# A change to a kernel

A Trainium2 kernel in raw Bass. Each change is traced through the code before it is run; then its result is given, and at the end why.

## The inputs

From the reference program:

~~~python
D_MODEL = 1024
BATCH = 1
SEQ = 1024
DEPTH = 2
GRID_W = 64
CTX_LEN = 256
HEAD_DIM = 64
BLOCK = 128
WINDOW = 128
ATTN_SCALE = HEAD_DIM ** -0.5
ROPE_THETA = 10000.0
AXIS_FREQS = HEAD_DIM // 4
A_HEADS = 4
A_KV_HEADS = 2
B_HEADS = 4
B_KV_HEADS = 2
C_HEADS = 8
C_HEAD_DIM = 64
C_INNER = C_HEADS * C_HEAD_DIM
C_GROUPS = 2
C_STATE = 128
C_CONV = 5
C_CHUNK = 128
C_CONV_CH = C_INNER + 2 * C_GROUPS * C_STATE
MIX_WIDTH = (A_HEADS + B_HEADS) * HEAD_DIM + C_INNER
PROJ_SIZES = (A_HEADS * HEAD_DIM, A_KV_HEADS * HEAD_DIM, A_KV_HEADS * HEAD_DIM,
              B_HEADS * HEAD_DIM, B_KV_HEADS * HEAD_DIM, B_KV_HEADS * HEAD_DIM,
              C_INNER, C_CONV_CH, 2 * C_HEADS)
IN_COLS = sum(PROJ_SIZES)
D_FF = -(-8 * D_MODEL // (3 * 256)) * 256
DEEPNORM_ALPHA = (2 * DEPTH) ** 0.25
DEEPNORM_BETA = (8 * DEPTH) ** -0.25
LN_EPS = 1e-5
RMS_EPS = 1e-6
F32 = jnp.float32
kernel_name = 'hybrid_hymba_dit_prefix_block'
_drawn_inputs = setup_inputs
def setup_inputs(seed: int = 0) -> dict:
    key = jax.random.key(seed)
    ks = jax.random.split(key, 23)
    nrm = lambda k, shape, scale: jax.random.normal(k, shape, F32) * scale
    dt0 = jnp.exp(jax.random.uniform(ks[13], (DEPTH, 2, C_HEADS), F32, math.log(1e-3), math.log(1e-1)))
    return {
        'x': nrm(ks[0], (BATCH, SEQ, D_MODEL), 1.0),
        'c': nrm(ks[1], (BATCH, D_MODEL), 1.0),
        'ctx': nrm(ks[2], (BATCH, CTX_LEN, D_MODEL), 1.0),
        'c_ctx': nrm(ks[3], (D_MODEL,), 1.0),
        'w_ada': nrm(ks[4], (DEPTH, D_MODEL, 6 * D_MODEL), 0.5 * D_MODEL ** -0.5),
        'b_ada': nrm(ks[5], (DEPTH, 6 * D_MODEL), 0.01),
        'w_in': nrm(ks[6], (DEPTH, D_MODEL, IN_COLS), D_MODEL ** -0.5),
        'sink': nrm(ks[7], (DEPTH, A_HEADS), 0.5),
        'q_gain': 1.0 + nrm(ks[8], (DEPTH, HEAD_DIM), 0.02),
        'k_gain': 1.0 + nrm(ks[9], (DEPTH, HEAD_DIM), 0.02),
        'conv_w': nrm(ks[10], (DEPTH, C_CONV, C_CONV_CH), C_CONV ** -0.5),
        'conv_b': nrm(ks[11], (DEPTH, C_CONV_CH), 0.01),
        'a_log': jnp.log(jax.random.uniform(ks[12], (DEPTH, 2, C_HEADS), F32, 1.0, 16.0)),
        'dt_bias': dt0 + jnp.log(-jnp.expm1(-dt0)),
        'd_skip': 1.0 + nrm(ks[14], (DEPTH, C_HEADS), 0.02),
        'gnorm_w': 1.0 + nrm(ks[15], (DEPTH, C_INNER), 0.02),
        'w_out': nrm(ks[16], (DEPTH, MIX_WIDTH, D_MODEL), DEEPNORM_BETA * MIX_WIDTH ** -0.5),
        'ln1_g': 1.0 + nrm(ks[17], (DEPTH, D_MODEL), 0.02),
        'ln1_b': nrm(ks[18], (DEPTH, D_MODEL), 0.01),
        'ln2_g': 1.0 + nrm(ks[19], (DEPTH, D_MODEL), 0.02),
        'ln2_b': nrm(ks[20], (DEPTH, D_MODEL), 0.01),
        'w_gu': nrm(ks[21], (DEPTH, D_MODEL, 2 * D_FF), D_MODEL ** -0.5),
        'w_down': nrm(ks[22], (DEPTH, D_FF, D_MODEL), DEEPNORM_BETA * D_FF ** -0.5),
    }
def setup_inputs(seed=0):
    import zlib
    import numpy as np
    out = dict(_drawn_inputs(seed))
    spreads = {}
    factors = {'ctx': 8.0,
     'c_ctx': 4.588,
     'b_ada': 8.0,
     'sink': 64.0,
     'q_gain': 8.0,
     'k_gain': 8.0,
     'conv_b': 8.0,
     'd_skip': 35.859,
     'gnorm_w': 30.076,
     'ln1_b': 4.07,
     'ln2_b': 4.028}
    for name, (base, spread) in spreads.items():
        noise = np.random.default_rng([zlib.crc32(name.encode()), seed]).standard_normal(out[name].shape)
        drawn = base * np.exp(spread * noise) if base else spread * noise
        out[name] = __import__('jax').numpy.asarray(drawn.astype(out[name].dtype))
    for name, factor in factors.items():
        out[name] = (out[name] * factor).astype(out[name].dtype)
    return out
~~~

## The kernel

This version passes the check below. Parts that the changes do not touch are left out, as marked.

~~~python
from contextlib import ExitStack
import numpy as np
import concourse.bass as bass
from concourse import mybir
ALU = mybir.AluOpType
ACT = mybir.ActivationFunctionType
AX = mybir.AxisListType
F32 = mybir.dt.float32
F32R = mybir.dt.float32r
P = 128
D = 1024
SEQ = 1024
CTX = 256
TOK = SEQ + CTX
# ... lines 15 to 32 left out
CHUNKS = ((0, 512), (512, 512), (SEQ, CTX))
# ... lines 34 to 93 left out
        self.hi = at("h_hi", [P, KT, TOK], F32R, kb=0)
        self.lo = at("h_lo", [P, KT, TOK], F32R, kb=40)
# ... lines 96 to 110 left out
        self.ps = ctx.enter_context(nc.psum_tensor("ps", [P, 8 * 512], F32))
# ... lines 112 to 118 left out
    def sem(self, name):
        self.stage_sems.append(self.nc.alloc_semaphore(name))
        return self.stage_sems[-1]
# ... lines 122 to 127 left out
    def bank(self, b, n=512):
        return self.ps[:, 512 * b:512 * b + n]
# ... lines 130 to 135 left out
        self.tiles_in, self.ada = tiles_in, ada
# ... lines 137 to 139 left out
def raw(t):
    return t.bitcast(F32)
def three_pass(pe, out, w_hi, w_lo, h_hi, h_lo, first, last):
    pe.matmul(out, w_hi, h_hi, start=first, stop=False)
    pe.matmul(out, w_hi, h_lo, start=False, stop=False)
    return pe.matmul(out, w_lo, h_hi, start=False, stop=last)
class At:
    def __init__(self, n, par, kind, i, j, half, m2):
        self.n, self.par, self.kind, self.i, self.j, self.half, self.m2 = n, par, kind, i, j, half, m2
    def number(self, c):
        return self.m2 if c == 2 else self.n
def over(eng, segments, chunks_of, body, start=0):
# ... lines 152 to 165 left out
class Modulation:
    SLOTS = 4
    def __init__(self, pl, l, first, end, scale_tiles, conditions=2, product_kb=144):
        self.conditions = conditions
        self.pl, self.l, self.first, self.end, self.scale_tiles = pl, l, first, end, scale_tiles
# ... lines 171 to 181 left out
        pl, a = self.pl, self.pl.a
# ... lines 183 to 191 left out
    def silu(self, act):
        act.wait_ge(self.cond_in, 16)
        act.activation(self.cond[:, :, :], self.cond[:, :, :], ACT.Silu).then_inc(self.cond_ready, 1)
# ... lines 195 to 208 left out
        pl, begin = self.pl, self.first if begin is None else begin
# ... lines 210 to 233 left out
def first_inputs(pl):
    a = pl.a
    ada = Modulation(pl, 0, SH1, SC2, SC2)
# ... lines 237 to 239 left out
    consts_in, spilled, plus_one, biased, scaled, rounded, kept, rest = (pl.sem(f"open_{x}") for x in (
# ... lines 241 to 286 left out
    def scalar(act, between):
        ada.silu(act)
        for k in range(KT):
            act.wait_ge(biased, k + 1)
            act.wait_ge(x_in[k], 16)
            if k >= 3:
                act.wait_ge(rest, k - 2)
            for (t0, t1), who in (((0, SEQ), 0), ((SEQ, TOK), 1)):
                act.activation(tmp[k % 3][:, t0:t1], pl.x[:, k, t0:t1], ACT.Identity,
                               bias=pl.mod[:, SH1 + k, who:who + 1],
                               scale=pl.mod[:, SC1 + k, who:who + 1]).then_inc(scaled, 1)
            act.wait_ge(scaled, 2 * k + 2)
            act.activation(pl.hi[:, k, :], tmp[k % 3][:, :], ACT.Copy).then_inc(rounded, 1)
            act.activation(pl.x[:, k, :], pl.x[:, k, :], ACT.Copy, scale=ALPHA).then_inc(kept, 1)
            act.wait_ge(kept, k + 1)
            act.dma_start(pl.x_dram[:, k, :], pl.x[:, k, :]).then_inc(spilled, 16)
            if k == 0:
                between()
        act.wait_ge(spilled, KT * 16)
    return Lead({c: [(rest, KT)] for c in range(3)}, lambda pe: None, scalar, vector, sync=sync, tiles_in=rest,
                ada=ada)
class Ring:
    def __init__(self, pl, tag, raw_kb=(167, 171), hi_kb=(175, 179), lo_kb=(183, 187)):
        self.raw = [pl.at(f"wraw{tag}{s}", [P, D], F32, kb=raw_kb[s]) for s in range(2)]
        self.hi = [pl.at(f"whi{tag}{s}", [P, KT, P], F32R, kb=hi_kb[s]) for s in range(2)]
        self.lo = [pl.at(f"wlo{tag}{s}", [P, KT, P], F32R, kb=lo_kb[s]) for s in range(2)]
        self.one = pl.small[:, 2:3].broadcast_to([P, D])
        self.loaded = [pl.sem(f"w_loaded{tag}{s}") for s in range(2)]
        self.rounded = pl.sem(f"w_rounded{tag}")
# ... lines 316 to 330 left out
        hi = self.hi[n % 2][:, :, :].rearrange("p k n -> p (k n)")
# ... lines 332 to 334 left out
        hi, lo = (t[at.par][:, :, :].rearrange("p k n -> p (k n)") for t in (self.hi, self.lo))
        pool.wait_ge(self.rounded, at.n + 1)
        pool.tensor_tensor(lo, self.raw[at.par][:, :], raw(hi), ALU.subtract).then_inc(self.ready, 1)
    def split(self, pool, at, done):
        w, hi, lo = self.raw[at.par][:, :], self.hi[at.par], self.lo[at.par]
        hi, lo = (t[:, :, :].rearrange("p k n -> p (k n)") for t in (hi, lo))
# ... lines 341 to 345 left out
def multiply_block(pl, pe, ring, at, chunks, full, taken, ready=None, order=ORDER):
# ... lines 347 to 377 left out
        self.pl, self.l, self.last, self.lead = pl, l, last, lead
# ... lines 379 to 389 left out
        self.ada = lead.ada
# ... lines 391 to 394 left out
        return (0, 1) if self.last and kind in ("q0", "q1") else ORDER
# ... lines 396 to 402 left out
        pl = self.pl
# ... lines 404 to 408 left out
        pl, ada, begun = self.pl, self.ada, self.begun
# ... lines 410 to 428 left out
        pl = self.pl
# ... lines 430 to 460 left out
        t0, tn = CHUNKS[c]
# ... lines 462 to 464 left out
    def evictions(self, act, before=None):
# ... lines 466 to 475 left out
    def scalar(self, act):
        self.open_banks(act)
        self.lead.scalar(act, lambda: self.ring.round_first(act))
        self.evictions(act)
    def sums(self, dve):
        ada = self.ada
# ... lines 482 to 767 left out
def attend(pl, l, last):
# ... lines 769 to 841 left out
        def scores(self, t0=0, n=None):
# ... lines 843 to 859 left out
    def turned_part(w, g, rest):
        first, end = groups[w.kind][g]
        return turned[w.par][:, first:end, rest, :]
    def turned_source(w, g):
        first, end = groups[w.kind][g]
        return pl.bank(w.turned_bank(g), (end - first) * P).rearrange("p (t q) -> p t q", q=P)
    with nc.Block() as block:
# ... lines 867 to 905 left out
        def _(pe):
# ... lines 907 to 935 left out
            def transposes(w, g):
                first, end = groups[w.kind][g]
# ... lines 938 to 943 left out
            def values(w, g):
                first, end = groups[w.kind][g]
# ... lines 946 to 1060 left out
        def _(act):
# ... lines 1062 to 1080 left out
            def turned_copy(w, g):
                act.wait_ge(t_full, w.all + (g + 1))
                first, end = groups[w.kind][g]
# ... lines 1084 to 1102 left out
def project_ssd(pl, l, last):
# ... lines 1104 to 1140 left out
    number = {x: q for q, x in enumerate(flat)}
    through = {of: max(q for x, q in number.items() if x[0] == of) + 1 for of, _ in flat}
    parts = ((SEQ, CTX, (2,)), (0, 510, (0,)), (510, 514, (0, 1)))
    per_block = len(parts) * CONV
    ada = scan_modulation(pl, l)
# ... lines 1146 to 1326 left out
def scan(pl, l, last):
# ... lines 1328 to 1342 left out
    both = lambda name, shape, kb0, kb1: [at(f"{tag}_{name}{s}", [P, *shape], F32, kb=kb)
                                          for s, kb in enumerate((kb0, kb1))]
# ... lines 1345 to 1353 left out
    def sem(name):
        return pl.sem(f"{tag}_{name}")
# ... lines 1356 to 1373 left out
    with nc.Block() as block:
# ... lines 1375 to 1431 left out
        def _(pe):
# ... lines 1433 to 1469 left out
            def products(o):
# ... lines 1471 to 1475 left out
                cols = slice(P * c, P * (c + 1))
# ... lines 1477 to 1493 left out
            def offsets(o):
# ... lines 1495 to 1503 left out
                cols = slice(P * c, P * (c + 1))
# ... lines 1505 to 1714 left out
    def __init__(self, pl, tag, chunks, gcol, bcol, sc, sh, signals=SEMS):
        self.pl, self.chunks, self.gcol, self.bcol, self.sc, self.sh = pl, chunks, gcol, bcol, sc, sh
# ... lines 1717 to 1722 left out
        t0, tn = CHUNKS[c]
# ... lines 1724 to 1727 left out
        t0, tn = CHUNKS[c]
# ... lines 1729 to 1732 left out
        pl, g, b = self.pl, self.pl.prm[:, self.gcol:self.gcol + KT], self.pl.prm[:, self.bcol:self.bcol + KT]
# ... lines 1734 to 1782 left out
    def shift(self, act, c, between=None):
# ... lines 1784 to 1789 left out
    def residual(self, act, c, between=None):
# ... lines 1791 to 1812 left out
def first_norm(pl, l, part, chunks, signals=Norm.SEMS):
    return Norm(pl, f"n{l}{part}", chunks, LN1G, LN1B, SC2, SH2, signals)
def norm_tiles(pl):
# ... lines 1816 to 1818 left out
    pairs = {c: pl.at(f"n_x_pairs{c}", [P, KT // 2, CHUNKS[c][1]], F32, kb=kb)
# ... lines 1820 to 1824 left out
        self.raw = [pl.at(f"{tag}_wraw{s}", [P, D], F32, kb=170 + 4 * s) for s in range(2)]
        self.hi = [pl.at(f"{tag}_whi{s}", [P, D], F32R, kb=kb) for s, kb in enumerate((162, 150, 154))]
        self.lo = [pl.at(f"{tag}_wlo{s}", [P, D], F32R, kb=kb) for s, kb in enumerate((166, 178, 182))]
        self.early = [pl.at(f"{tag}_wearly{s}", [P, D], F32, kb=kb) for s, kb in enumerate((150, 158))]
def project_out(pl, l, last):
# ... lines 1830 to 1836 left out
    w_hi = [pl.at(f"{tag}_whi{s}", [P, KT, P], F32R, kb=170 + 4 * s) for s in range(2)]
    w_lo = [pl.at(f"{tag}_wlo{s}", [P, KT, P], F32R, kb=178 + 4 * s) for s in range(2)]
    flat = lambda t: t[:, :, :].rearrange("p k n -> p (k n)")
    ffn = pl.ffn
    def sem(name):
        return pl.sem(f"{tag}_{name}")
# ... lines 1843 to 1847 left out
    normed, turned, rounded, rest = ([sem(f"{x}{p}") for p in range(2)]
# ... lines 1849 to 1870 left out
    with nc.Block() as block:
# ... lines 1872 to 1900 left out
        def _(pool):
# ... lines 1902 to 1908 left out
            def split(p):
# ... lines 1910 to 2110 left out
class TailNorm:
    PAIRS = KT // 2
    ada = None
    def __init__(self, pl, l, spans, names):
        self.pl, self.l, self.spans = pl, l, spans
# ... lines 2116 to 2125 left out
        self.down_taken, self.taken_at = down_taken, taken_at
        self.act_in, self.act_all = act_in, act_all
    def tile(self, c, k, t=None):
        t0, tn = self.spans[c]
# ... lines 2130 to 2136 left out
    def pair(self, eng, c, j, signal=None):
        eng.wait_ge(self.down_taken, self.taken_at + self.order.index(c) * KT + 2 * j + 2)
        eng.tensor_tensor(self.tile(c, j, self.pl.hi_f32), self.tile(c, 2 * j), self.tile(c, 2 * j + 1), ALU.add) \
# ... lines 2140 to 2145 left out
        mm = pe.matmul(self.mean_bank(c), self.pl.c(MEAN), self.tile(c, j, self.pl.hi_f32),
                       start=(j == 0), stop=(j == self.PAIRS - 1))
# ... lines 2148 to 2162 left out
        mm = pe.matmul(self.var_bank(c), self.pl.c(MEAN), self.sq_pair(c, j), start=(j == 0),
                       stop=(j == self.PAIRS - 1))
        if j == self.PAIRS - 1:
            mm.then_inc(self.var_full[c], 1)
    def root(self, act, c):
        place, former = self.ROOTS[c]
# ... lines 2169 to 2175 left out
    def invert(self, dve, c):
        dve.wait_ge(self.rooted[c], 1)
        place = self.ROOTS[c][0]
        dve.reciprocal(self.inverse(c), self.sd[:, place:place + self.spans[c][1]]).then_inc(self.inverted[c], 1)
    def normalise(self, eng, c, k):
# ... lines 2181 to 2183 left out
        eng.tensor_tensor(self.tile(c, k), self.tile(c, k), self.inverse(c), ALU.mult).then_inc(self.normed[c], 1)
class NextNorm(TailNorm):
# ... lines 2186 to 2188 left out
    ROOTS = {0: (0, None), 1: (0, 0), 2: (0, 1)}
# ... lines 2190 to 2193 left out
        self.whole_even, self.whole_odd, self.hi_in, self.split, self.split_late = (
            {c: pl.sem(f"{tag}_{name}{c}") for c in self.order}
            for name in ("whole_even", "whole_odd", "hi_in", "split", "split_late"))
# ... lines 2197 to 2214 left out
    def lo(self, eng, c, k, signal):
        self.wait_whole(eng, c, k)
        eng.wait_ge(self.hi_in[c], k + 1)
        eng.tensor_tensor(self.tile(c, k, self.pl.lo), self.tile(c, k, self.pl.lo_f32),
# ... lines 2219 to 2264 left out
        pl, nxt = self.pl, self.next
        if c not in nxt.chunks_of("q0"):
            return
        ring, (t0, tn) = nxt.ring, CHUNKS[c]
# ... lines 2269 to 2275 left out
    def wait_split(self, pe, c, k):
        late = sum(j <= k for j in self.LATE) if c < 2 else 0
        if c < 2 and k in self.LATE:
            pe.wait_ge(self.split_late[c], late)
        else:
            pe.wait_ge(self.split[c], k + 1 - late)
# ... lines 2282 to 2310 left out
        k, t0, t1 = self.STORES[m]
# ... lines 2312 to 2332 left out
    def scalar(self, act):
        nxt = self.next
        nxt.open_banks(act)
        for c in ORDER:
            act.wait_ge(self.act_in[c], self.act_all)
        nxt.ring.round_first(act)
        for k in range(KT):
            self.square(act, 0, k)
        for k in range(3):
            self.square(act, 1, k)
        self.root(act, 0)
        for k in (3, 4):
            self.square(act, 1, k)
        act.wait_ge(self.factored, 5)
        for k in range(4):
            self.halves(act, 0, k)
        for k in (5, 6, 7):
            self.square(act, 1, k)
        for k in range(4, KT):
            self.halves(act, 0, k)
        self.root(act, 1)
        self.store(act, 0)
        for k in range(KT):
            self.square(act, 2, k)
        self.evict_first(act, 0)
        for k in range(KT):
            self.halves(act, 1, k)
        self.root(act, 2)
        act.wait_ge(nxt.full[1], 3)
        nxt.ring.round_block(act, 2)
        self.store(act, 1)
        for k in range(KT):
            self.halves(act, 2, k)
        self.evict_first(act, 1)
        nxt.evictions(act, self.before_block)
    def factors(self, dve):
        pl, g, b = self.pl, self.pl.prm[:, LN2G:LN2G + KT], self.pl.prm[:, LN2B:LN2B + KT]
# ... lines 2370 to 2384 left out
        hi, lo = (t[n][:, :, :].rearrange("p k n -> p (k n)") for t in (ring.hi, ring.lo))
# ... lines 2386 to 2433 left out
class LastNorm(TailNorm):
    NAMES = NextNorm.NAMES
    ROOTS = {0: (0, None), 1: (0, 0), 2: (256, 0)}
# ... lines 2437 to 2447 left out
        pl = self.pl
# ... lines 2449 to 2495 left out
    def scalar(self, act):
        pl = self.pl
        def out(c, k):
            act.wait_ge(self.normed[c], k + 1)
            act.activation(self.tile(c, k), self.tile(c, k), ACT.Identity, bias=pl.prm[:, LN2B + k:LN2B + k + 1],
                           scale=pl.prm[:, LN2G + k:LN2G + k + 1]).then_inc(self.x_done[c], 1)
        for k in range(KT):
            self.square(act, 0, k)
        self.root(act, 0)
        for c in (1, 2):
            for k in range(KT):
                self.square(act, c, k)
        self.root(act, 1)
        self.root(act, 2)
        for k in range(KT):
            out(1, k)
        for k in range(4):
            out(0, k)
        for k in range(KT):
            out(2, k)
# ... lines 2516 to 2523 left out
        pl = self.pl
# ... lines 2525 to 2557 left out
class LaterModulation:
# ... lines 2559 to 2561 left out
        self.pl, self.l = pl, l
# ... lines 2563 to 2581 left out
    def silu(self, act, c):
        act.wait_ge(self.cond_in, 16 * (c + 1))
        act.activation(self.cond, self.cond, ACT.Silu).then_inc(self.cond_ready, 1)
# ... lines 2585 to 2598 left out
        pl = self.pl
# ... lines 2600 to 2608 left out
        dve.wait_ge(self.biased, 3)
class SevenProducts:
# ... lines 2611 to 2617 stand in the diff
        half = self.HALF
        self.forms = [f for f in self.HOMES if not (last and f == "a21")]
        self.hi = {f: pl.at(f"{tag}_{f}_hi", [P, half, P], F32R, kb=self.HOMES[f]) for f in self.forms}
        self.lo = {f: pl.at(f"{tag}_{f}_lo", [P, half, P], F32R, kb=self.HOMES[f] + 2) for f in self.forms}
        self.t_hi = {j: pl.at(f"{tag}_t{j}_hi", [P, half, 512], F32R, kb=kb)
                     for j, kb in ((1, 112), (2, 80), (3, 96), (4, 120))}
        self.t_lo = {j: pl.at(f"{tag}_t{j}_lo", [P, half, 512], F32R, kb=kb)[:, :, :]
                     for j, kb in ((1, 128), (2, 88), (3, 104))}
        self.t_lo[4] = pl.lo[:, 0:half, 512:1024]
        self.t_sum = {j: pl.at(f"{tag}_t{j}_sum", [P, half, 512], F32, kb=kb)[:, :, :]
                      for j, kb in ((1, 128), (2, 88), (3, 104))}
# ... lines 2629 to 2632 left out
        self.t4 = pl.at(f"{tag}_t4", [P, half, 512], F32, kb=186)
        self.s2 = pl.at(f"{tag}_s2", [P, 512], F32, kb=138)
# ... lines 2635 to 2640 left out
        self.results = [r for r in ("u2", "u3", "v", "c22", "c11", "c21", "gate0", "c12", "gate_short",
                                    "gate1")
                        if short or r != "gate_short"]
        self.silus = ("silu0", "silu_short", "silu1") if short else ("silu0", "silu1")
        (self.made, self.rounded, self.formed, self.summed, self.combined, self.silued, self.a_in) = (
            pl.sem(f"{tag}_{x}") for x in ("made", "rounded", "formed", "summed", "combined", "silued", "a_in"))
# ... lines 2647 to 2653 stand in the diff
        self.quarter = {"a11": g[:, 0:n], "a12": g[:, n:2 * n], "a21": u[:, 0:n], "a22": u[:, n:2 * n]}
        self.width = SEQ if last else TOK
    def flat(self, t):
        return t[:, :, :].rearrange("p k n -> p (k n)")
    def wait_made(self, eng, m, p):
        eng.wait_ge(self.made, p * len(self.products) + self.products.index(m) + 1)
    def wait_rounded(self, eng, f, p):
        eng.wait_ge(self.rounded, p * len(self.forms) + self.forms.index(f) + 1)
    def wait_formed(self, eng, f, p):
        eng.wait_ge(self.formed, p * len(self.forms) + self.forms.index(f) + 1)
    def wait_summed(self, eng, f, p):
        eng.wait_ge(self.summed, p * len(self.sums) + self.sums.index(f) + 1)
    def wait_result(self, eng, r, p):
        eng.wait_ge(self.combined, p * len(self.results) + self.results.index(r) + 1)
    def wait_silu(self, eng, r, p):
        eng.wait_ge(self.silued, p * len(self.silus) + self.silus.index(r) + 1)
    def bank(self, p, b, n=512):
        return self.pl.bank(4 * (p % 2) + b, n)
    def wait_used(self, eng, f, p):
        if not self.last and f in ("a11", "a21", "a12", "a22"):
            return self.wait_made(eng, {"a11": "g1", "a12": "g2", "a21": "h1", "a22": "h2"}[f], p)
        self.wait_made(eng, {"a11": "m1", "s2": "m6", "s1": "m5", "s3": "m7", "a12": "m2", "a22": "m4",
                             "s4": "m3"}[f], p)
# ... lines 2677 to 2703 left out
        pl = self.pl
# ... lines 2705 to 2713 left out
    def round_t(self, act, j):
        act.wait_ge(self.t_in, j)
        if j == 1:
            act.wait_ge(self.x_out[1], 16 * 4)
        src = self.t4[:, :, :] if j == 4 else self.t_sum[j]
        act.activation(self.t_hi[j][:, :, :], src, ACT.Copy).then_inc(self.t_rounded, 1)
    def quarter_of(self, t, k, c):
        return raw(t[:, self.HALF * k:self.HALF * (k + 1), 512 * c:512 * (c + 1)])
    def t1(self, dve):
        pl, q = self.pl, self.quarter_of
        spare, out = self.t_spare[1], self.t_sum[1]
        dve.tensor_tensor(spare, q(pl.hi, 0, 1), q(pl.hi, 0, 0), ALU.subtract).then_inc(self.t_part, 1)
        dve.tensor_tensor(out, q(pl.lo, 0, 1), q(pl.lo, 0, 0), ALU.subtract).then_inc(self.t_part, 1)
        dve.wait_ge(self.t_part, 2)
        dve.tensor_tensor(out, out, spare, ALU.add).then_inc(self.t_in, 1)
    def t2(self, dve):
        pl, q = self.pl, self.quarter_of
        out = self.t_sum[2]
        dve.wait_ge(self.t_in, 1)
        dve.wait_ge(self.x_out[0], 16 * 4)
        dve.tensor_tensor(out, q(pl.hi, 1, 1), self.t_sum[1], ALU.subtract).then_inc(self.t_part, 1)
        dve.wait_ge(self.t_part, 3)
        dve.tensor_tensor(out, out, q(pl.lo, 1, 1), ALU.add).then_inc(self.t_in, 1)
    def t3(self, dve):
        pl, q = self.pl, self.quarter_of
        spare, out = self.t_spare[3], self.t_sum[3]
        dve.wait_ge(self.x_out[1], 16 * 4)
        dve.tensor_tensor(spare, q(pl.hi, 1, 1), q(pl.hi, 0, 1), ALU.subtract).then_inc(self.t_part, 1)
# ... lines 2742 to 2759 stand in the diff
        if f in self.quarter:
            (self.gate_in if f in ("a11", "a12") else self.up_in)(act, p)
            src = self.quarter[f]
            if p:
                self.wait_used(act, f, p - 1)
        elif f == "s2":
            self.wait_summed(act, f, p)
            if p:
                self.wait_used(act, f, p - 1)
            src = self.s2[:, :]
        else:
            self.wait_summed(act, f, p)
            src = self.sum_of[f]
        act.activation(self.flat(self.hi[f]), src, ACT.Copy).then_inc(self.rounded, 1)
# ... lines 2774 to 2785 left out
        dve.tensor_tensor(self.sum_of["s1"], self.quarter["a21"], self.quarter["a22"], ALU.add) \
# ... lines 2787 to 2793 left out
        dve.tensor_tensor(self.s2[:, :], self.sum_of["s1"], self.quarter["a11"], ALU.subtract) \
            .then_inc(self.summed, 1)
    def sum_s3(self, dve, p):
        if p:
            self.wait_made(dve, "m7", p - 1)
        dve.tensor_tensor(self.sum_of["s3"], self.quarter["a11"], self.quarter["a21"], ALU.subtract) \
            .then_inc(self.summed, 1)
    def sum_s4(self, dve, p):
        self.wait_summed(dve, "s2", p)
# ... lines 2803 to 2806 left out
    def tensor(self, pe, p):
        pl, half = self.pl, self.HALF
        def product(name, f, x_hi, x_lo, out, first=True, final=True):
            self.wait_formed(pe, f, p)
            for k in range(half):
                mm = three_pass(pe, out, self.hi[f][:, k, :], self.lo[f][:, k, :], x_hi[:, k, :], x_lo[:, k, :],
                                first and k == 0, final and k == half - 1)
            mm.then_inc(self.made, 1)
        def plain(k, t0, tn):
            rows = slice(half * k, half * (k + 1))
# ... lines 2817 to 2823 stand in the diff
                product(name, f, *plain(k, SEQ, CTX), self.bank(p, 3)[:, CTX * up:CTX * (up + 1)], first, final)
        if p >= 2:
            self.wait_result(pe, "c11", p - 2)
        product("m1", "a11", *plain(0, 0, 512), self.bank(p, 0), True)
# ... lines 2828 to 2830 left out
        if p >= 2:
            self.wait_result(pe, "c12", p - 2)
# ... lines 2833 to 2837 left out
        if p >= 2 and not self.last:
            self.wait_result(pe, "gate_short", p - 2)
# ... lines 2840 to 2843 left out
        if not self.last:
            self.wait_silu(pe, "silu_short", p)
# ... lines 2846 to 2848 left out
        product("m3", "s4", *plain(1, 512, 512), self.bank(p, 2), True)
    def scalar(self, act, p, between=None):
        more = p + 1 < self.COUNT
        gated = self.gated[p % 2]
        self.wait_made(act, "m1", p)
# ... lines 2854 to 2867 stand in the diff
        if more:
            self.round_form(act, "a12", p + 1)
            for f in ("a22",) if self.last else ("a21", "a22"):
                self.round_form(act, f, p + 1)
        if between is not None:
            between()
        self.wait_result(act, "c12", p)
        act.activation(self.u2[:, :], self.u2[:, :], ACT.Silu).then_inc(self.silued, 1)
        if more:
            self.round_form(act, "s4", p + 1)
    def vector(self, dve, p, between=()):
        more = p + 1 < self.COUNT
        gated = self.gated[p % 2]
        between = list(between)
# ... lines 2882 to 2921 left out
def feed_forward(pl, l, last, follow):
# ... lines 2923 to 2932 left out
    n_down = KT * len(chunks)
    act_hi = pl.at(f"{tag}_ahi", [P, 2, TOK], F32R, kb=120)
# ... lines 2935 to 2940 left out
    end = n_iter - 1
    LAST_TURN, LAST_READY = 2, 10
# ... lines 2943 to 2948 stand in the diff
    def act_source(i, f, c):
        t0, tn = CHUNKS[c]
        if (i, f) == (1, 1):
            return early_short[:, :] if c == 2 else early_act[:, t0:t0 + tn]
        return gated[f][:, t0:t0 + tn]
    def sem(name):
        return pl.sem(f"{tag}_{name}")
    loaded = [sem(f"loaded{s}") for s in range(2)]
    rounded, ready = sem("rounded"), sem("ready")
# ... lines 2958 to 2961 left out
    act_hi_in = {c: sem(f"act_hi_in{c}") for c in chunks}
# ... lines 2963 to 2968 stand in the diff
    pairs = seven.COUNT
    follow.begin(ready, LAST_READY, down_full, end * n_down + KT * len(follow.order) + 1, down_taken,
                 end * n_down + 2, act_in, end * 2 + 2)
    with nc.Block() as block:
        @block.sync
        def _(sp):
            for s in range(2, len(blocks)):
                if s >= 4:
                    sp.wait_ge(ready, s - 1)
                sp.dma_start(w.raw[s % 2][:, :], a["w_ffn"][l, 0, blocks[s]]).then_inc(loaded[s % 2], 16)
            def block_load(i, j):
                par = (j + 1) % 2
                sp.dma_start(w.raw[par][:, :], a["w_ffn"][l, i, j]).then_inc(loaded[par], 16)
            def act_load(i, f):
                sp.wait_ge(seven.act_out[f], 16 * i)
                q = 2 * (i - 1) + f
                if (i, f) == (1, 1):
                    seven.wait_used(sp, "a11", pairs - 1)
                    sp.dma_start(early_act[:, :], pl.act_dram[:, q, 0:SEQ]).then_inc(raw_act_in[f], 16)
                    if not last:
                        sp.dma_start(early_short[:, :], pl.act_dram[:, q, SEQ:TOK]).then_inc(raw_act_in[f], 16)
                    return
                if i <= 2:
                    sp.wait_ge(seven.act_out[f], 16 * (1 + pairs // 2))
                if i >= 2:
                    for c in chunks:
                        sp.wait_ge(act_in[c], (i - 1) * 2 + f + 1)
                sp.dma_start(gated[f][:, 0:whole_width], pl.act_dram[:, q, 0:whole_width]) \
                    .then_inc(raw_act_in[f], 16)
# ... lines 2998 to 3014 left out
            for p in range(pairs):
# ... lines 3016 to 3026 left out
                if p + 1 == pairs:
                    act_load(1, 0)
                    act_load(1, 1)
                    seven.wait_made(sp, "m7", pairs - 1)
# ... lines 3031 to 3034 left out
            seven.wait_made(sp, "m4", pairs - 1)
            sp.dma_start(seven.corner(pl.lo_f32), pl.corner_dram[:, 1]).then_inc(seven.corner_in, 16)
            for i in range(1, end):
                if i + 1 < end:
                    for f in range(2):
# ... lines 3040 to 3049 stand in the diff
                sp.wait_ge(gu_full[1], 9)
            sp.dma_start(seven.corner(pl.hi_f32), pl.corner_dram[:, 0]).then_inc(seven.corner_in, 16)
            for j in range(6):
                if j < 2:
                    sp.wait_ge(down_ready, 2 * (end - 2) + j + 1)
# ... lines 3055 to 3059 left out
        def _(pool):
            pool.sem_inc(ready, 2)
            one = pl.small[:, 2:3].broadcast_to([P, D])
            def split(number, par, place):
                hi, lo = w.hi[place][:, :], w.lo[place][:, :]
                pool.tensor_tensor(hi, w.raw[par][:, :], one, ALU.mult).then_inc(rounded, 1)
                pool.wait_ge(rounded, number)
                pool.tensor_tensor(lo, w.raw[par][:, :], raw(hi), ALU.subtract).then_inc(ready, 1)
# ... lines 3068 to 3074 left out
            def split_second(j):
                pool.wait_ge(loaded[(j + 1) % 2], 48 + 16 * (j // 2 + j % 2))
                if j in (1, 2):
                    pool.wait_ge(down_full, n_down + 1)
# ... lines 3079 to 3081 left out
            def split_last(j):
                past = (5 if (j + 1) % 2 == 0 else 4) + pairs + end - 1
                pool.wait_ge(loaded[(j + 1) % 2], 16 * (past + j // 2 + 1))
                if j == 0:
                    pool.wait_ge(down_full, (end - 1) * n_down + 1)
                elif j in (1, 2):
                    pool.wait_ge(down_full, end * n_down + 1)
                else:
                    pool.wait_ge(gu_full[1], LAST_TURN * 4 + {3: 2, 4: 3, 5: 4}[j])
                split(LAST_READY + j, (j + 1) % 2, slot[j])
# ... lines 3092 to 3108 stand in the diff
                for f in range(2):
                    pool.wait_ge(act_hi_in[c], i * 2 + f + 1)
                    if i == 1:
                        seven.wait_silu(pool, "silu0", pairs - 1)
                    pool.tensor_tensor(act_lo[:, f, t0:t0 + tn], act_source(i, f, c),
                                       raw(act_hi[:, f, t0:t0 + tn]), ALU.subtract).then_inc(act_in[c], 1)
            def act_rest(i, f, part, turn=None):
                for c in part:
                    t0, tn = CHUNKS[c]
                    pool.wait_ge(act_hi_in[c], i * 2 + ((f if turn is None else turn) + 1))
                    pool.tensor_tensor(act_lo[:, f, t0:t0 + tn], gated[f][:, t0:t0 + tn],
                                       raw(act_hi[:, f, t0:t0 + tn]), ALU.subtract).then_inc(act_in[c], 1)
# ... lines 3121 to 3127 left out
            split_opening(6)
            act_rest(0, 1, late, turn=0)
# ... lines 3130 to 3135 stand in the diff
                split_down(i, 0)
                if i > 1:
# ... lines 3138 to 3151 left out
        def _(pe):
# ... lines 3153 to 3169 left out
            def down(i, places, after=None):
                d = 0
                for c in chunks if after is None else after.order:
                    t0, tn = CHUNKS[c] if after is None else after.spans[c]
                    pe.wait_ge(act_in[c if after is None else after.source(c)], i * 2 + 2)
                    for n in range(KT):
# ... lines 3176 to 3182 stand in the diff
                        d += 1
                        if after is not None:
                            after.after_down(pe, c, n)
            norm.mean(pe, 1)
            for s, (j, part, place) in enumerate(opening):
# ... lines 3188 to 3201 left out
                pe.wait_ge(g_taken[c], 5)
                pe.wait_ge(u_taken[c], 5)
# ... lines 3204 to 3219 stand in the diff
            pe.wait_ge(ready, LAST_READY + 7)
            down(end, (slot[4], slot[5]), follow)
            follow.tensor(pe)
        @block.scalar
        def _(act):
            for c in chunks:
                act.sem_inc(g_taken[c], 1)
            def silu(i, f, part, turn=None):
                o = f if turn is None else turn
                for c in part:
                    t0, tn = CHUNKS[c]
                    act.wait_ge(gu_full[c], i * 4 + (2 * o + (2 if c == 1 else 1)))
                    act.activation(gated[f][:, t0:t0 + tn], pl.bank(c, tn), ACT.Silu) \
                        .then_inc(g_taken[c], 1)
            def round_act(i, f, part, turn=None):
                for c in part:
# ... lines 3236 to 3238 left out
                    act.activation(act_hi[:, f, t0:t0 + tn], gated[f][:, t0:t0 + tn], ACT.Copy) \
                        .then_inc(act_hi_in[c], 1)
# ... lines 3241 to 3256 left out
            else:
                norm.residual(act, 1)
                round_act(0, 1, late, turn=0)
                silu(0, 0, late, turn=1)
            round_act(0, 0, late, turn=1)
# ... lines 3262 to 3292 stand in the diff
                    seven.bring_back(act, 1, pl.lo, pl.lo_f32)
            seven.bring_back(act, 2, pl.hi, pl.hi_f32)
            silu(LAST_TURN, 0, chunks)
            round_act(end, 0, chunks)
            silu(LAST_TURN, 1, chunks)
            round_act(end, 1, chunks)
            follow.scalar(act)
        @block.vector
        def _(dve):
            for c in chunks:
                dve.sem_inc(u_taken[c], 1)
            dve.sem_inc(down_taken, 2)
# ... lines 3305 to 3312 left out
            def add(i, c, after=None):
# ... lines 3314 to 3316 left out
                    who = after.who(c).start
                for n in range(KT):
# ... lines 3319 to 3325 stand in the diff
                        after.after_add(dve, c, n)
            dve.wait_ge(second_rounded, 1)
# ... lines 3328 to 3354 left out
            dve.wait_ge(down_full, n_down + 1)
            dve.wait_ge(norm.split[1], KT)
            seven.t1(dve)
# ... lines 3358 to 3373 stand in the diff
                seven.vector(dve, p, [] if ada is None else
                             [lambda n=n: ada.product(dve, n) for n in ada.in_pair(p)])
            for i in range(1, end):
# ... lines 3377 to 3469 left out
~~~

## The check

Each version is built for the chip and then run in the instruction-level simulator with its race detector on. The run must end, and the outputs must be finite and agree with the reference within bounds. A version can fail by a data race, a semaphore race, a deadlock, NaN or inf, wrong values, a read of memory that it has not written, or a refusal by the build. The simulator fills memory that was never written with NaN and refuses most reads of bytes that still belong to an earlier tile.

## Change 1, to the kernel above

~~~diff
--- before.py
+++ after.py
@@ -2611,7 +2611,7 @@
     HALF = KT // 2
     COUNT = 16
     FIRST = 2
-    HOMES = {"s2": 182, "s1": 162, "s3": 166, "a11": 158, "a12": 154, "a21": 150, "a22": 186, "s4": 190}
+    HOMES = {"a11": 158, "s2": 182, "s1": 162, "s3": 166, "a12": 154, "a21": 150, "a22": 186, "s4": 190}
     def __init__(self, pl, l, last, w, gated, loaded):
         self.pl, self.l, self.last, self.w, self.gated, self.loaded = pl, l, last, w, gated, loaded
         tag = f"h{l}"
@@ -2647,7 +2647,8 @@
         self.t_part, self.corner_out, self.corner_in = (pl.sem(f"{tag}_{x}") for x in ("t_part", "corner_out", "corner_in"))
         self.x_out = [pl.sem(f"{tag}_x_out{j}") for j in range(2)]
         self.corner_back = pl.sem(f"{tag}_corner_back")
-        self.t_in, self.t_rounded, self.t_split = (pl.sem(f"{tag}_t_{x}") for x in ("in", "rounded", "split"))
+        self.t_in, self.t_rounded, self.t_split, self.t1_split = (
+            pl.sem(f"{tag}_t_{x}") for x in ("in", "rounded", "split", "one_split"))
         self.act_out = [pl.sem(f"{tag}_act_out{s}") for s in range(2)]
         g, u = w.raw[1], w.raw[0]
         n = half * P
@@ -2742,18 +2743,32 @@
         dve.tensor_tensor(out, q(pl.lo, 1, 1), q(pl.lo, 0, 1), ALU.subtract).then_inc(self.t_part, 1)
         dve.wait_ge(self.t_part, 5)
         dve.tensor_tensor(out, out, spare, ALU.add).then_inc(self.t_in, 1)
-    def t4_sum(self, dve):
+    def t4_begin(self, dve):
+        pl, q = self.pl, self.quarter_of
+        dve.wait_ge(self.t_in, 2)
+        dve.tensor_tensor(self.t4[:, :, :], q(pl.hi, 1, 0), self.t_sum[2], ALU.subtract).then_inc(self.t_part, 1)
+    def t4_end(self, dve):
         pl, q = self.pl, self.quarter_of
         out = self.t4[:, :, :]
-        dve.wait_ge(self.t_in, 2)
-        dve.tensor_tensor(out, q(pl.hi, 1, 0), self.t_sum[2], ALU.subtract).then_inc(self.t_part, 1)
         dve.wait_ge(self.t_part, 6)
         dve.tensor_tensor(out, out, q(pl.lo, 1, 0), ALU.add).then_inc(self.t_in, 1)
+    def wait_split(self, eng, j):
+        if j == 1:
+            eng.wait_ge(self.t1_split, 1)
+        else:
+            eng.wait_ge(self.t_split, j - 1)
+    def split_t1(self, pool):
+        pool.wait_ge(self.t_in, 2)
+        pool.wait_ge(self.t_rounded, 1)
+        pool.tensor_tensor(self.t_lo[1], self.t_sum[1], raw(self.t_hi[1][:, :, :]), ALU.subtract) \
+            .then_inc(self.t1_split, 1)
     def split_t(self, dve, j):
         dve.wait_ge(self.t_in, j)
         dve.wait_ge(self.t_rounded, j)
         if j == 4:
             dve.wait_ge(self.corner_out, 32)
+        if j == 2:
+            dve.wait_ge(self.t_part, 6)
         src = self.t4[:, :, :] if j == 4 else self.t_sum[j]
         dve.tensor_tensor(self.t_lo[j], src, raw(self.t_hi[j][:, :, :]), ALU.subtract).then_inc(self.t_split, 1)
     def round_form(self, act, f, p):
@@ -2817,7 +2832,7 @@
             return pl.hi[:, rows, t0:t0 + tn], pl.lo[:, rows, t0:t0 + tn]
         def turned(j):
             if p == 0:
-                pe.wait_ge(self.t_split, j)
+                self.wait_split(pe, j)
             return self.t_hi[j], self.t_lo[j]
         def short(name, f, k, up, first, final=True):
             if not self.last:
@@ -2854,14 +2869,12 @@
         if p:
             self.wait_silu(act, "silu0", p - 1)
         act.activation(self.a[:, :], self.bank(p, 0), ACT.Copy).then_inc(self.a_in, 1)
-        if more:
-            for f in ("s2", "s1", "s3"):
-                self.round_form(act, f, p + 1)
         self.wait_result(act, "c11", p)
         act.wait_ge(self.act_out[p % 2], 16 * (1 + p // 2))
         act.activation(gated[:, 0:512], self.a[:, :], ACT.Silu).then_inc(self.silued, 1)
         if more:
-            self.round_form(act, "a11", p + 1)
+            for f in ("a11", "s2", "s1", "s3"):
+                self.round_form(act, f, p + 1)
         if not self.last:
             self.wait_made(act, "g2", p)
             act.activation(gated[:, SEQ:TOK], self.bank(p, 3)[:, 0:CTX], ACT.Silu).then_inc(self.silued, 1)
@@ -2943,6 +2956,7 @@
     whole_width = SEQ if last else TOK
     w_hi = w.hi + [pl.at(f"{tag}_whi3", [P, D], F32R, kb=158)]
     w_lo = w.lo + [pl.at(f"{tag}_wlo3", [P, D], F32R, kb=186)]
+    down_bank = lambda i: 4 if 1 <= i < end else 6
     places_of = lambda i: (0, 2) if i % 2 else (1, 3)
     early_act = pl.at(f"{tag}_early_act", [P, SEQ], F32, kb=158)
     early_short = pl.at(f"{tag}_early_short", [P, CTX], F32, low=9760)
@@ -2963,6 +2977,7 @@
     act_in = {c: sem(f"act_in{c}") for c in chunks}
     down_full, down_taken = sem("down_full"), sem("down_taken")
     down_rounded, down_ready = sem("down_rounded"), sem("down_ready")
+    first_down_rounded = sem("first_down_rounded")
     raw_act_in = [sem(f"raw_act_in{f}") for f in range(2)]
     x_in = {c: sem(f"x_in{c}") for c in chunks}
     seven = SevenProducts(pl, l, last, w, gated, loaded)
@@ -3040,10 +3055,10 @@
                         sp.wait_ge(down_ready, 2 * (i - 1) + f + 1)
                         block_load(i + 1, 4 + f)
                     act_load(i + 1, 0)
+                    act_load(i + 1, 1)
                     if ada is not None:
                         for n in ada.in_turn(i):
                             ada.load(sp, n)
-                    act_load(i + 1, 1)
             if ada is not None:
                 sp.wait_ge(ada.done, len(ada.ORDER))
             else:
@@ -3092,17 +3107,18 @@
             def split_down(i, f):
                 par, place, number = 1 - f, places_of(i)[f], 2 * (i - 1) + f + 1
                 pool.wait_ge(loaded[par], 16 * ((4, 5)[f] + pairs + i))
+                hi, lo = w_hi[place][:, :], w_lo[place][:, :]
                 if i == 1:
-                    seven.wait_used(pool, "a12", pairs - 1)
-                    seven.wait_made(pool, "m2", pairs - 1)
-                elif i == 2:
+                    pool.wait_ge(first_down_rounded, number)
+                    pool.tensor_tensor(lo, w.raw[par][:, :], raw(hi), ALU.subtract).then_inc(down_ready, 1)
+                    return
+                if i == 2:
                     seven.gated_done(pool, pairs - 1)
                     seven.wait_made(pool, "m3", pairs - 1)
                 else:
                     pool.wait_ge(down_full, (i - 1) * n_down + 1)
-                hi, lo = w_hi[place][:, :], w_lo[place][:, :]
                 pool.tensor_tensor(hi, w.raw[par][:, :], one, ALU.mult).then_inc(down_rounded, 1)
-                pool.wait_ge(down_rounded, number)
+                pool.wait_ge(down_rounded, number - 2)
                 pool.tensor_tensor(lo, w.raw[par][:, :], raw(hi), ALU.subtract).then_inc(down_ready, 1)
             def stored_rest(i, c):
                 t0, tn = CHUNKS[c]
@@ -3130,6 +3146,7 @@
             act_rest(0, 0, late, turn=1)
             for j in range(4):
                 split_second(j)
+            seven.split_t1(pool)
             for p in range(pairs):
                 seven.gpsimd(pool, p)
             for i in range(1, end):
@@ -3176,7 +3193,7 @@
                         pe.wait_ge(down_taken, i * n_down + (d + 1))
                         for f in range(2):
                             cols = slice(n * P, (n + 1) * P)
-                            mm = three_pass(pe, pl.bank(6 + d % 2, tn), w_hi[places[f]][:, cols],
+                            mm = three_pass(pe, pl.bank(down_bank(i) + d % 2, tn), w_hi[places[f]][:, cols],
                                             w_lo[places[f]][:, cols], act_hi[:, f, t0:t0 + tn],
                                             act_lo[:, f, t0:t0 + tn], f == 0, f == 1)
                         mm.then_inc(down_full, 1)
@@ -3204,16 +3221,12 @@
             pe.wait_ge(down_taken, n_down + 2)
             for p in range(pairs):
                 seven.tensor(pe, p)
-            seven.wait_silu(pe, "silu0", pairs - 1)
             seven.wait_result(pe, "c21", pairs - 1)
-            seven.wait_result(pe, "c12", pairs - 1)
-            if not last:
-                seven.wait_silu(pe, "silu_short", pairs - 1)
-                seven.wait_result(pe, "gate_short", pairs - 1)
             for i in range(1, end):
                 pe.wait_ge(down_ready, 2 * i)
                 down(i, places_of(i))
             pe.wait_ge(seven.corner_back, 2)
+            seven.wait_result(pe, "gate1", pairs - 1)
             for j in range(4):
                 pe.wait_ge(ready, LAST_READY + (j + 2))
                 gate_up(LAST_TURN, j, chunks, slot[j])
@@ -3262,31 +3275,50 @@
             seven.spill(act, norm.split[1], down_taken, n_down - KT + 3)
             seven.round_t(act, 1)
             silu(1, 0, chunks)
-            for j in (2, 3, 4):
-                seven.round_t(act, j)
+            seven.round_t(act, 2)
+            seven.round_t(act, 3)
+            seven.round_form(act, "a11", 0)
             act.wait_ge(gu_full[1], 8)
-            for f in ("s2", "s1", "s3", "a11"):
+            for f in ("s2", "s1", "s3"):
                 seven.round_form(act, f, 0)
             silu(1, 1, chunks)
+            seven.round_t(act, 4)
             seven.round_form(act, "a12", 0)
             act.wait_ge(gu_full[1], 9)
             if not last:
                 seven.round_form(act, "a21", 0)
-            act.wait_ge(seven.t_split, 4)
+            seven.wait_split(act, 4)
             for f in ("a22", "s4"):
                 seven.round_form(act, f, 0)
+            def round_down(f):
+                act.wait_ge(loaded[1 - f], 16 * ((4, 5)[f] + pairs + 1))
+                act.activation(w_hi[places_of(1)[f]][:, :], w.raw[1 - f][:, :], ACT.Copy) \
+                    .then_inc(first_down_rounded, 1)
+            def stored_round(i, c):
+                t0, tn = CHUNKS[c]
+                for f in range(2):
+                    act.wait_ge(raw_act_in[f], 16 * (i + (0 if last or f == 0 else 1)))
+                    act.activation(act_hi[:, f, t0:t0 + tn], act_source(i, f, c), ACT.Copy) \
+                        .then_inc(act_hi_in[c], 1)
+            def first_of_down():
+                seven.wait_made(act, "m7", pairs - 1)
+                round_down(0)
+                seven.wait_used(act, "a12", pairs - 1)
+                round_down(1)
+                seven.wait_made(act, "m4", pairs - 1)
+                stored_round(1, chunks[0])
             for p in range(pairs):
-                seven.scalar(act, p, (lambda: ada.silu(act, 0)) if ada is not None and p == 0 else None)
-            seven.wait_made(act, "m4", pairs - 1)
+                between = None
+                if p == pairs - 1:
+                    between = first_of_down
+                elif p == 0 and ada is not None:
+                    between = lambda: ada.silu(act, 0)
+                seven.scalar(act, p, between)
             for i in range(1, end):
-                for c in chunks:
-                    t0, tn = CHUNKS[c]
+                for c in chunks[1:] if i == 1 else chunks:
                     if i > 1:
                         act.wait_ge(down_full, (i - 1) * n_down + KT * (chunks.index(c) + 1) + 1)
-                    for f in range(2):
-                        act.wait_ge(raw_act_in[f], 16 * (i + (0 if last or f == 0 else 1)))
-                        act.activation(act_hi[:, f, t0:t0 + tn], act_source(i, f, c), ACT.Copy) \
-                            .then_inc(act_hi_in[c], 1)
+                    stored_round(i, c)
                 if ada is not None and ada.SWITCH in ada.in_turn(i):
                     ada.silu(act, 1)
                 if i == 2:
@@ -3319,7 +3351,7 @@
                     d = (chunks if after is None else after.order).index(c) * KT + n
                     dve.wait_ge(down_full, i * n_down + (d + 2))
                     x = pl.x[:, n, t0:t0 + tn]
-                    dve.scalar_tensor_tensor(out=x, in0=pl.bank(6 + d % 2, tn),
+                    dve.scalar_tensor_tensor(out=x, in0=pl.bank(down_bank(i) + d % 2, tn),
                                              scalar=pl.mod[:, G2 + n, who:who + 1], in1=x,
                                              op0=ALU.mult, op1=ALU.add).then_inc(down_taken, 1)
                     if after is not None:
@@ -3358,16 +3390,17 @@
             seven.t2(dve)
             seven.t3(dve)
             gate(1, 0, chunks)
-            seven.t4_sum(dve)
-            for j in (1, 2, 3):
-                seven.split_t(dve, j)
             dve.wait_ge(gu_full[1], 7)
             seven.sum_s1(dve, 0)
             seven.sum_s2(dve, 0)
+            seven.t4_begin(dve)
+            seven.split_t(dve, 2)
             seven.sum_s3(dve, 0)
+            seven.split_t(dve, 3)
+            seven.t4_end(dve)
             dve.wait_ge(gu_full[1], 9)
             seven.split_t(dve, 4)
-            dve.wait_ge(seven.t_split, 4)
+            seven.wait_split(dve, 4)
             seven.sum_s4(dve, 0)
             gate(1, 1, chunks)
             for p in range(pairs):
~~~

### Trace

1. The diff in order.
   - `HOMES`: `a11` moves to the front, which changes the `forms` indices.
   - New semaphore `t1_split`.
   - `t4_sum` splits into `t4_begin`/`t4_end`. `split_t1` goes to the pool, and `wait_split` counts `t_split` from 2.
   - ACT `scalar` rounds `a11, s2, s1, s3` after the silu of `c11`.
   - `down_bank`: banks 4, 5 for 1 <= i < end, else 6, 7.
   - New semaphore `first_down_rounded`.
   - SP moves `act_load(i + 1, 1)` earlier.
   - `split_down` leaves the rounding for i = 1 to ACT, and `number - 2` replaces `number`.
   - PE loses four waits before `down` and gains `gate1` before the last `gate_up`.
   - ACT reorders the opening and adds `first_of_down`.
   - DVE `add` follows `down_bank`, and the DVE opening is reordered.

2. Form numbering. `wait_rounded` uses `forms.index`. The new list is a11, s2, s1, s3, a12, a21, a22, s4. ACT rounds a11, s2, s1, s3, a12, a21, a22, s4 for p = 0 and in the same order for p + 1; with `last`, a21 is absent from both. The pool's forming order is left out. The ACT count agrees.

3. `t_part`: t1 gives 2, t2 gives 3, t3 gives 5, `t4_begin` gives 6. `t4_end` waits for 6. `split_t(2)` overwrites `t_sum[2]` (`t_lo[2]` is at the same 88 KiB) and now waits for 6, the last read of it. `split_t1` overwrites `t_sum[1]`. Its readers are `round_t(1)` (`t_rounded` 1) and the first instruction of `t2`, which is complete before `t_in` 2. Both waits are present. `t_split` now reaches 1, 2, 3 for j = 2, 3, 4, and `wait_split` asks for j - 1. Closed.

4. Can the opening deadlock? ACT: t2, t3, a11, then s2, s1, s3, then silu(1,1), then t4. DVE: s1, s2, `t4_begin`, split 2 (needs `t_rounded` 2), s3, split 3 (needs `t_rounded` 3), `t4_end`, split 4 (needs `t_rounded` 4). ACT's s3 needs DVE only as far as its s3, just behind split 2, whose rounding is already issued. ACT's t4 needs `t4_end`, which needs `t_rounded` 3. No cycle.

5. Does `a11`, rounded before `gu_full[1]` 8, land on live weights? Its home 158 to 162 KiB is `whi3`. `silu(1, 0, chunks)` precedes it on ACT, and `round_t(3)` needs `t_in` 3, which DVE reaches only after `down_full` n_down + 1. The passing code already overwrote `wlo3` (t4 at 186) after gate(1,0), before 9, so place 3 cannot be the block finishing at 9. `split_second` makes only j = 1, 2 wait for the first down. The slot table is left out, but the printed `split` takes its places from `w.hi` and `w.lo`, which have three each, so no gate or up block lies in place 3.

6. `first_of_down` on ACT in pair 15. `round_down(0)` writes `w_hi[0]`, 162 to 166, the home of s1, after m7. `round_down(1)` writes 154 to 158, the home of a12, after `wait_used`. The pool then writes lo at 166 (s3) and 182 (s2) after `first_down_rounded` 1 and 2. `stored_round(1, chunks[0])` writes act_hi, two pieces of 2 KiB at 120 and 125 KiB if `chunks[0]` is chunk 0. These lie inside `t_hi[4]` (120 to 128), and m4 is waited for. For f = 1, `raw_act_in` needs 32 when not last (two DMAs), 16 when last. These match.

7. Can this callback block its own inputs? It stands before the silu of u2. PE's m4 stands ahead of PE's wait for `silu_short`, and PE waits for no silu1 in the printed lines. SP issues the loads that the callback needs ahead of its own wait for m7, and `act_load(1, 0)` needs the store of pair 14. No printed cycle.

8. `down_rounded`: i = 2, f = 0 has number 3 and waits for 1, the first increment. Closed by arithmetic.

9. Entering the down blocks. Pair 15 owns banks 4 to 7. `bank(p, 0)` is guarded by `c11` (the wait before m1). `combined` counts in order with c21 after c11, and `wait_result(pe, "c21", pairs - 1)` remains. The guard of bank(p, 1) is left out. Banks 6 and 7 are not written by down 1 to 9, so the removed c12 and gate_short waits are not needed there. The new `gate1` wait returns them before the last turn.

10. Leaving the down blocks: who still reads banks 4 and 5 when PE moves on? 22 blocks of 128 in D_FF, two per turn, suggest n_iter = 11 and end = 10. Each `down` product waits `down_taken, i * n_down + (d + 1)`, with 2 as the starting count. For i = 9, n_down = 24, product d = 23 asks 240, which covers the adds through d = 21 only. The adds of d = 22 (bank 4) and d = 23 (bank 5) are not waited for. With `last`, n_down = 16, and d = 14 and 15 are likewise open.

11. What does `gate_up(LAST_TURN, ...)` write? Gate outputs are `pl.bank(c, tn)`, banks 0 to 2. Its body is left out, yet old down products held 6 and 7 alongside gate and up, which leaves 3 to 5 for the up outputs: chunk 1 in bank 4, chunk 2 in bank 5. The `down_bank` rule itself keeps 6, 7 for i = 0 and i = end, exactly where gate_up is interleaved, in agreement.

12. Does any wait order DVE's last adds of down 9 before up writes bank 4? `corner_back` 2 comes from ACT's restore. `gate1` of pair 15 precedes the adds on DVE. `ready, LAST_READY + 3` comes from `split_last(1)`, whose wait is `down_full, end * n_down + 1`: PE's completion, not the adds. `u_taken` at 5 dates from gate(1,1). The next `down_taken` wait is in `down(end)`, after gate_up. While down used 6 and 7, that later wait was sufficient; now it comes too late for banks 4 and 5. The Trainium skill's PSUM page says a TensorE write and a VectorE read of one bank and quadrant must be kept apart, whatever the address.

13. The gap is long in time (the gate product comes between), so values would probably survive, but nothing printed orders the pair. A wait inside the omitted gate_up could still close it.

14. Forecast: counts, homes and the opening close. The open place is the hand-over of banks 4 and 5 from the adds of down 9 to the last turn's up product: a PSUM access pair with no ordering, which the race detector would report.

Verdict before the run: it fails with a data race (chance of passing: 36 in 100).

### Result

The version failed with a data race.

~~~text
PsumBankConflict: PSUM bank conflict (core 0): PE WRITE(ps) and the earlier DVE READ(ps) both use PSUM bank 5, partitions 0-31, and nothing orders them: the earlier instruction is DVE instruction #1655 and engine PE is only synchronized with DVE instructions through #1653.
Prior Instruction I-19634 : DVE TensorScalarPtr wait:S[f0_down_full]>=241 out=[dt.float32@x_res_63_set+9472:[[10240, 128], [1, 512]]] in=[dt.float32@ps_set+2560:[[4096, 128], [1, 512]], dt.float32@mod_51_set+94:[[96, 128], [1, 1]], dt.float32@x_res_63_set+9472:[[10240, 128], [1, 512]]] op0=AluOpType.mult reverse0=False op1=AluOpType.add reverse1=False apply_transpose=False is_tensor_scalar_addr=False is_scalar_tensor_tensor=True is_tensor_tensor_scan=False negate_second_output=False  update:S[f0_down_taken]++1
Current Instruction I-16307 :  PE Matmult wait:S[f0_u_taken2]>=5 out=[dt.float32@ps_set+2560:[[4096, 128], [1, 256]]] in=[dt.float32r@h_hi_59_set+1024:[[10240, 128], [1, 256]], dt.float32r@f_whi0_91_set:[[1024, 128], [1, 128]]] start_tensor_calc=True stop_tensor_calc=False tile_size=(128, 128) tile_position=(0, 0) 
~~~

## Trying a fix

Steps 10 to 12 found this. DVE instruction #1655, waiting for f0_down_full 241, is the bank 5 add of d = 23; PE's matmul, behind f0_u_taken2 5, knows only #1653, d = 21. PE must see down_taken at end * n_down + 2, covering bank 4 too.

~~~diff
--- before.py
+++ after.py
@@ -3228,4 +3228,5 @@
             pe.wait_ge(seven.corner_back, 2)
             seven.wait_result(pe, "gate1", pairs - 1)
+            pe.wait_ge(down_taken, end * n_down + 2)
             for j in range(4):
                 pe.wait_ge(ready, LAST_READY + (j + 2))
~~~

The opening 2 plus 24 adds for each of blocks 0 to 9 make 242, so the wait covers both open adds; with `last`, 16 per block make 162. No deadlock is expected, since those adds need only down products already issued, and the adds of block `end` come after it. The remaining risk is a second fault after this point or in the layer with `last`, which this run may never have reached. Chance of passing: 87 in 100.

The patched version passed the check.

The pass confirms that the missing order on `down_taken` was the fault, and the check found no second one in the layer with `last`; the patched version was not run on a chip. The wait cures the race for banks 4 and 5. It stands before `j = 0`, likely a gate product in banks 0 to 2, so it orders more than needed and gives up that product's overlap with the last two adds. A wait before `j = 1` would likely do.

## Why change 1 failed

The rule comes from the message and the Trainium skill's PSUM page: engines that use one bank and quadrant must be ordered, whatever the address. `ready` leads back to `down_full`, which counts PE products and not DVE reads. Before the change the adds read banks 6 and 7, and `down(end)` waits on `down_taken` before it reuses them. That page says an overlap raises an error and corrupts data; whether these two accesses would overlap on a chip was not measured.

The trace in hindsight. Steps 10 to 12 decided it and hold. The message bears out the inferred `n_down` = 24 and `end` = 10, and step 11's placing of chunk 2's output in bank 5. It also settles step 13's doubt: no omitted wait in `gate_up` orders this pair.

Bank 4 for chunk 1 stays an inference. Steps 2, 5, 9 and 11 leaned on omitted lines, and step 13's view that values would survive is a guess that was not run. The patched version differs from the failing one by one wait and passes, so the check found nothing against the points closed in steps 3, 4, 6, 7 and 8.

To carry over. When a product moves to other PSUM banks, find the next writer of the new banks and check that some chain of waits puts it after the last reads there; here a wait on `down_taken`, which the adds raise, does so. A wait that leads back only to the producing engine's own count, or one that comes after the new writer, does not order the pair.
